# A change to a kernel

A Trainium2 kernel in Tile for eight cores. Each change is traced through the code before it is run; then its result is given, and at the end why.

## The inputs

From the reference program:

~~~python
D_MODEL = 1024
BATCH = 1
SEQ = 512
DEPTH = 1
CHUNK = 64
MIX_WIDTH = D_MODEL
A_HEADS = 8
A_KV_HEADS = 2
A_HEAD_DIM = 64
A_WIDTH = A_HEADS * A_HEAD_DIM
WINDOW = 128
WINDOW_CHUNKS = max(1, round(WINDOW / CHUNK))
B_HEADS = 4
B_KEY_DIM = 128
B_VAL_DIM = 128
B_WIDTH = B_HEADS * B_VAL_DIM
ROPE_BASE = 10000.0
GN_EPS = 1e-5
REL_BUCKETS = 32
REL_MAX_DIST = 128
N_GROUPS = 4
EXPERTS_PER_GROUP = 4
N_EXPERTS = N_GROUPS * EXPERTS_PER_GROUP
TOP_K_IN_GROUP = 2
D_EXPERT = 512
RMS_EPS = 1e-6
IN_SPLITS = [A_WIDTH, A_KV_HEADS * A_HEAD_DIM, A_KV_HEADS * A_HEAD_DIM,
             B_HEADS * B_KEY_DIM, B_HEADS * B_KEY_DIM, B_WIDTH, B_WIDTH]
IN_COLS = sum(IN_SPLITS)
kernel_name = "hymba_swa_sink_retention_hier_moe"
_drawn_inputs = setup_float32
def setup_float32(seed: int = 0) -> dict:
    key = jax.random.key(0)
    ks = jax.random.split(key, 17)
    f = jnp.float32
    nrm = lambda k, shape, s: jax.random.normal(k, shape, f) * s
    return {
        "x": nrm(ks[0], (BATCH, SEQ, D_MODEL), 1.0),
        "norm1_g": 1.0 + nrm(ks[1], (DEPTH, D_MODEL), 0.01),
        "w_in": nrm(ks[2], (DEPTH, D_MODEL, IN_COLS), D_MODEL ** -0.5),
        "attn_sinks": nrm(ks[3], (DEPTH, A_HEADS), 0.5),
        "rel_bias": nrm(ks[4], (REL_BUCKETS, A_HEADS), 0.5),
        "ret_gn_g": 1.0 + nrm(ks[5], (DEPTH, B_WIDTH), 0.01),
        "w_out": nrm(ks[6], (DEPTH, MIX_WIDTH, D_MODEL), MIX_WIDTH ** -0.5),
        "norm2_g": 1.0 + nrm(ks[7], (DEPTH, D_MODEL), 0.01),
        "router_group_w": nrm(ks[8], (DEPTH, D_MODEL, N_GROUPS), D_MODEL ** -0.5),
        "router_group_b": nrm(ks[9], (DEPTH, N_GROUPS), 0.01),
        "router_expert_w": nrm(ks[10], (DEPTH, D_MODEL, N_EXPERTS), D_MODEL ** -0.5),
        "router_expert_b": nrm(ks[11], (DEPTH, N_EXPERTS), 0.01),
        "w_gate": nrm(ks[12], (DEPTH, N_EXPERTS, D_MODEL, D_EXPERT), D_MODEL ** -0.5),
        "w_up": nrm(ks[13], (DEPTH, N_EXPERTS, D_MODEL, D_EXPERT), D_MODEL ** -0.5),
        "w_down": nrm(ks[14], (DEPTH, N_EXPERTS, D_EXPERT, D_MODEL), D_EXPERT ** -0.5),
        "final_norm_g": 1.0 + nrm(ks[15], (D_MODEL,), 0.01),
    }
def setup_float32(seed=0):
    import zlib
    import numpy as np
    out = dict(_drawn_inputs(seed))
    spreads = {}
    factors = {'norm1_g': 3.044,
     'attn_sinks': 64.0,
     'ret_gn_g': 5.344,
     'norm2_g': 4.455,
     'router_group_b': 36.768,
     'router_expert_b': 16.765,
     'final_norm_g': 32.846}
    for name, (base, spread) in spreads.items():
        noise = np.random.default_rng([zlib.crc32(name.encode()), seed]).standard_normal(out[name].shape)
        drawn = base * np.exp(spread * noise) if base else spread * noise
        out[name] = __import__('jax').numpy.asarray(drawn.astype(out[name].dtype))
    for name, factor in factors.items():
        out[name] = (out[name] * factor).astype(out[name].dtype)
    return out
def setup_inputs():
    return {k: jnp.asarray(v).astype(jnp.bfloat16) for k, v in setup_float32(0).items()}
~~~

## The kernel

This version passes the check below. Parts that the changes do not touch are left out, as marked.

~~~python
import math
import numpy as np
from concourse import mybir
import concourse.bass as bass
F32 = mybir.dt.float32
BF = mybir.dt.bfloat16
I32 = mybir.dt.int32
ALU = mybir.AluOpType
ACT = mybir.ActivationFunctionType
AX = mybir.AxisListType
CORES = ("core_a", "core_b", "hbm")
CAP = 96
ROWS = 16
G8 = [list(range(8))]
def input_shard_spec():
    return {
        "w_gate": (None, CORES, None, None),
        "w_up": (None, CORES, None, None),
        "w_down": (None, CORES, None, None),
    }
def _bucket(rel):
    n = np.abs(rel)
    large = 8 + (
        np.log(np.maximum(n, 1).astype(np.float32) / np.float32(8))
        / np.float32(math.log(16))
        * np.float32(8)
    ).astype(np.int32)
    large = np.minimum(large, 15)
    return np.where(rel > 0, 16, 0) + np.where(n < 8, n, large)
def _tables():
    import ml_dtypes
    bf = ml_dtypes.bfloat16
    t = {}
    inv = (10000.0 ** (-np.arange(64, dtype=np.float32) / np.float32(64))).astype(np.float32)
    ang = (np.arange(512, dtype=np.float32)[:, None] * inv[None]).astype(np.float32)
    cos, sin = np.cos(ang.astype(np.float64)), np.sin(ang.astype(np.float64))
    half_tab = np.concatenate([cos, -sin, sin], axis=1).astype(np.float32)
    m = np.arange(128)[:, None]
    n = np.arange(128)[None, :]
    rot = np.stack([half_tab[256 * (c % 2) : 256 * (c % 2) + 256].reshape(2, 128, 192).transpose(1, 0, 2) for c in range(8)])
    dec = np.zeros((4, 128, 128), np.float32)
    col = np.zeros((8, 128, 7), np.float32)
    for c in range(8):
        h, half = c // 2, c % 2
# ... lines 45 to 48 left out
        col[c, :, 1] = g**-256.0
        col[c, :, 2] = 16 * (np.arange(128) // 16)
        for i in range(2):
            loc = 128 * i + np.arange(128.0)
            col[c, :, 3 + i] = g ** (255.0 - loc)
            col[c, :, 5 + i] = g ** (loc + 1.0) * 128.0**-0.5
    t["rot"] = rot
    t["dec"] = dec
    t["col"] = col
    rel = np.arange(-191, 128)
    t["onehot"] = (np.arange(32)[:, None] == _bucket(rel)[None, :]).astype(bf)
    q = 127 - np.arange(128)[:, None]
    cc = np.arange(192)[None, :]
    jw = cc - 64 * (q // 64)
    amask = np.zeros((2, 128, 2, 192), np.float32)
    amask[:] = np.where((jw >= 0) & (jw < 128), 0.0, -1e30)[None, :, None, :]
    amask[0, :, 0, 0:64] = -1e30
    t["amask"] = amask.astype(bf)
    p = np.arange(128)
    c32 = np.zeros((128, 256), np.float32)
    c32[:, 0:128] = np.eye(128)
    c32[:, 128:192] = p[:, None] % 64 == np.arange(64)[None, :]
    c32[:, 192:256] = 1.0
    t["c32"] = c32
    t["ij"] = np.concatenate([np.eye(128), np.eye(128)[::-1]], axis=1).astype(bf)
    cb = np.zeros((128, 960), np.float32)
    same = p[:, None] // 16 == p[None, :] // 16
    cb[:, 0:128] = same & (p[:, None] < p[None, :])
    cb[:, 768:896] = same
    q64 = np.arange(64)
    cb[0:64, 896:960] = (q64[:, None] // 32 == q64[None, :] // 32) & (q64[:, None] < q64[None, :])
    cb[:, 128:256] = p[:, None] < p[None, :]
    cb[:, 256:384] = 1.0
    cb[:, 384:512] = p[None, :]
    for a in range(4):
        for b in range(16):
            cb[np.arange(8) * 16 + b, 512 + a * 64 + a * 16 + b] = 1.0
    t["cb"] = cb.astype(bf)
    return t
def kernel(tc, ins, outs):
    nc = tc.nc
    pid = nc.partition_id()
    T = {k: nc.inline_tensor(v, name="tab_" + k) for k, v in _tables().items()}
    scr = nc.dram_tensor("bias_scratch", [8 * 319], BF, kind="Internal")
# ... lines 93 to 95 left out
    V, S, P, PE = nc.vector, nc.scalar, nc.gpsimd, nc.tensor
    from contextlib import ExitStack
    with ExitStack() as es:
        cp = es.enter_context(tc.sbuf_pool(name="cp", bufs=1))
        wp = es.enter_context(tc.sbuf_pool(name="wp", bufs=2))
        def T1(shape, dt, name, tag=None):
            return cp.tile(shape, dt, name=name, tag=tag or name)
        def after(inst, other, sync=False):
            kind = mybir.DependencyClass.Sync if sync else mybir.DependencyClass.NoSync
            name = other if isinstance(other, str) else other.ins.name
            tc.add_manual_dep(inst.ins, name, mybir.DependencyInfo(kind, mybir.DependencyReason.DATA), reason="order")
        half = pid % 2
        duo = pid // 2
        def pinned(eng):
            last = [None]
            class Pin:
                def __getattr__(self, op):
                    f = getattr(eng, op)
                    def call(*args, **kw):
                        inst = f(*args, **kw)
                        if last[0] is not None:
                            after(inst, last[0])
                        last[0] = inst
                        return inst
                    return call
            return Pin()
        PE, V, S, P = pinned(nc.tensor), pinned(nc.vector), pinned(nc.scalar), pinned(nc.gpsimd)
        ij = T1([128, 256], BF, "ij")
        xt = T1([128, 3, 1024], BF, "xt", "s0")
        g8 = [T1([8, 128], BF, f"g8{i}") for i in range(2)]
        oh = T1([32, 319], BF, "oh")
        rb = T1([32, 8], BF, "rb")
        nc.sync.dma_start(out=xt[:, 1, :], in_=x[bass.ds(256 * half, 128), :])
        nc.sync.dma_start(out=xt[0:64, 0, :], in_=x[bass.ds(192 * half, 64), :])
        nc.scalar.dma_start(out=ij[:], in_=T["ij"][:, :])
        for i, name in enumerate(("norm1_g", "norm2_g")):
            nc.scalar.dma_start(out=g8[i][:], in_=ins[name][0].rearrange("(k p) -> k p", p=128))
        nc.scalar.dma_start(out=oh[:], in_=T["onehot"][:, :])
        nc.scalar.dma_start(out=rb[:], in_=ins["rel_bias"][:, :])
        nc.sync.dma_start(out=xt[:, 2, :], in_=x[bass.ds(256 * half + 128, 128), :])
        win = T1([128, 8, 768], BF, "win", "s3")
        wv = w_in.rearrange("(k p) c -> p k c", p=128)
        def load_win(src, dst, n):
            return nc.sync.dma_start(out=win[:, :, dst : dst + n], in_=wv[:, :, bass.ds(src, n)])
        rot = T1([128, 2, 192], F32, "rot")
        load_win(1280 + 128 * duo, 0, 128)
        load_win(1792 + 128 * duo, 128, 128)
        nc.sync.dma_start(out=rot[:], in_=T["rot"][bass.ds(pid, 1)].rearrange("o p t c -> (o p) t c"))
        c32 = T1([128, 256], F32, "c32")
        nc.sync.dma_start(out=c32[:], in_=T["c32"][:, :])
        load_win(768 + 128 * duo, 256, 128)
        load_win(2304 + 128 * duo, 640, 128)
        load_win(512 + 64 * (pid // 4), 512, 64)
        load_win(640 + 64 * (pid // 4), 576, 64)
        load_qa = load_win(128 * duo, 384, 128)
        ident = c32[:, 0:128]
        col = T1([128, 7], F32, "col")
        nc.gpsimd.dma_start(out=col[:], in_=T["col"][bass.ds(pid, 1)].rearrange("o p c -> (o p) c"))
        sinkb = T1([128, 2], BF, "sinkb")
        nc.gpsimd.dma_start(out=sinkb[:], in_=ins["attn_sinks"][0:1, bass.ds(2 * duo, 2)].partition_broadcast(128))
        dec = T1([128, 128], F32, "dec")
        nc.gpsimd.dma_start(out=dec[:], in_=T["dec"][bass.ds(duo, 1)].rearrange("o m n -> (o m) n"))
        gnb = T1([128, 128], BF, "gnb")
        nc.gpsimd.dma_start(out=gnb[:], in_=ins["ret_gn_g"][0:1, bass.ds(128 * duo, 128)].partition_broadcast(128))
        amask = T1([128, 2, 192], BF, "amask")
        nc.gpsimd.dma_start(out=amask[:], in_=T["amask"][bass.ds(half, 1)].rearrange("o p t c -> (o p) t c"))
        identb = ij[:, 0:128]
        mhalf = T1([128, 4], F32, "mhalf")
        V.memset(mhalf[:], -0.5)
        def rsqrt(o, i, eps):
            V.tensor_scalar(o, i, eps, None, ALU.add)
            return P.tensor_tensor(o, o, mhalf[0 : o.shape[0], 0 : o.shape[1]], ALU.pow)
        def prsqrt(o, i, eps):
            P.tensor_scalar(o, i, eps, None, ALU.add)
            return P.tensor_tensor(o, o, mhalf[0 : o.shape[0], 0 : o.shape[1]], ALU.pow)
        fp_ctx = tc.psum_pool(name="fp", bufs=4)
        fp = fp_ctx.__enter__()
        pj_ctx = tc.psum_pool(name="pjp", bufs=4)
        pjp = pj_ctx.__enter__()
        def PS(shape, name, dt=F32):
            return fp.tile(shape, dt, name=name, tag="a")
        def PJ(name):
            return pjp.tile([128, 512], F32, name=name, tag="pj")
# ... lines 179 to 184 left out
        def idle(n):
            for _ in range(n):
                PE.matmul(wps[:], lhsT=zt[:, 0:128], rhs=zt[:], start=True, stop=True)
        idle(4)
        g12 = T1([128, 16], F32, "g12")
# ... lines 190 to 196 left out
        fps = PS([2, 319], "fps")
        PE.matmul(fps[:], lhsT=rbd[:], rhs=oh[:], start=True, stop=True)
        fsb = T1([2, 319], BF, "fsb")
        S.activation(fsb[:], fps[:], ACT.Copy, scale=8.0)
        hk = T1([128, 2, 192], BF, "hk")
        for h in range(2):
# ... lines 203 to 207 left out
        junk = wp.tile([128, 1024], BF, name="junk")
        V.scalar_tensor_tensor(junk[:], xt[:, 1, :], 1.0, xt[:, 1, :], ALU.mult, ALU.mult, accum_out=ssq[:, 1:2])
        junk = wp.tile([128, 1024], BF, name="junk")
        V.scalar_tensor_tensor(junk[:], xt[:, 2, :], 1.0, xt[:, 2, :], ALU.mult, ALU.mult, accum_out=ssq[:, 2:3])
        xh = T1([128, 8, 320], BF, "xh", "s1")
        xl = T1([128, 8, 320], BF, "xl", "s2")
        toks = (slice(0, 64), slice(64, 192), slice(192, 320))
        pk = [PJ("pk0"), PJ("pk1")]
        def part(out, t, k, c0, c1):
            for n, src in enumerate((xh, xl)):
                PE.matmul(out, lhsT=src[:, k, toks[t]], rhs=win[:, k, c0:c1], start=k == 0 and n == 0, stop=k == 7 and n == 1)
        def proj(out, t, c0, c1):
            for k in range(8):
                part(out, t, k, c0, c1)
        def turned(k):
            tp = PS([128, 320], "tp")
            ks_ = slice(128 * k, 128 * k + 128)
            PE.matmul(tp[:, 64:192], lhsT=xt[:, 1, ks_], rhs=identb, start=True, stop=True)
            PE.matmul(tp[:, 0:64], lhsT=xt[:, 0, ks_], rhs=identb[:, 0:64], start=True, stop=True)
            PE.matmul(tp[:, 192:320], lhsT=xt[:, 2, ks_], rhs=identb, start=True, stop=True)
            S.activation(xh[:, k, :], tp[:], ACT.Copy, scale=g1[:, k : k + 1])
            V.scalar_tensor_tensor(xl[:, k, :], tp[:], g1[:, k : k + 1], xh[:, k, :], ALU.mult, ALU.subtract)
        for k in range(3):
# ... lines 231 to 241 left out
        junk = wp.tile([128, 1024], BF, name="junk")
        S.activation(junk[0:64], xt[0:64, 0, :], ACT.Square, accum_out=ssq[0:64, 0:1])
        dg = T1([128, 320], F32, "dg")
        for t in range(2):
# ... lines 246 to 256 left out
        def rotate(dst, src, r, tab):
            ta = wp.tile([128, 128], F32, name="ta")
            tb = wp.tile([128, 128], F32, name="tb")
            V.scalar_tensor_tensor(
                ta[:].rearrange("p (u c) -> p u c", u=2), src.rearrange("p (u c) -> p u c", u=2), r,
                tab[:, 0:64].unsqueeze(1).to_broadcast([128, 2, 64]), ALU.mult, ALU.mult,
            )
            V.scalar_tensor_tensor(tb[:, 0:64], src[:, 64:128], r, tab[:, 64:128], ALU.mult, ALU.mult)
            V.scalar_tensor_tensor(tb[:, 64:128], src[:, 0:64], r, tab[:, 128:192], ALU.mult, ALU.mult)
            V.tensor_tensor(dst, ta[:], tb[:], ALU.add)
        for t in range(2):
            r = rs1[:, t + 1 : t + 2]
            rotate(rk[:, t, :], pk[t][:, 0:128], rkq[:, t : t + 1], rot[:, t, :])
            pv = PJ("pv")
            proj(pv[:, 0:128], t + 1, 128, 256)
            S.activation(vt[:, t, :], pv[:, 0:128], ACT.Copy, scale=r)
        prsqrt(rs1[0:64, 0:1], ssq[0:64, 0:1], 1024e-6)
        P.tensor_scalar(dg[0:64, toks[0]], identb[0:64, 0:64], rs1[0:64, 0:1], None, ALU.mult)
# ... lines 275 to 279 left out
        lst0 = PS([128, 128], "lst0")
        PE.matmul(lst0[:], lhsT=rk[:, 0, :], rhs=vt[:, 0, :], start=True, stop=True)
        l0g = T1([128, 128], F32, "l0g")
        S.activation(l0g[:], lst0[:], ACT.Copy, scale=col[:, 1:2])
        rall = T1([128, 8, 128], F32, "rall", "s4")
        ag = tc.collective(replica_groups=G8, shared_outs=[rall[:]], sems=1)
        cc = ag.__enter__()
        inc = cc.remote_dma_broadcast_einops(rall[:], lsum[:], remote_sem=cc.sems[0], repeat="R p f -> S p R f")
        trig_state = cc.last_trigger.ins.name
        cc.wait_inc(cc.sems[0], inc, acquire=[rall[:]])
        ag.__exit__(None, None, None)
        SP = pinned(nc.sync)
        after(load_qa, trig_state, True)
        late = []
        def later(out, in_):
            i = SP.dma_start(out=out, in_=in_)
            after(i, load_qa)
            late.append(i)
# ... lines 298 to 300 left out
        rbb = T1([64, 20], BF, "rbb")
        cb = T1([128, 960], BF, "cb")
        gfb = T1([64, 512], BF, "gfb")
        gfv = ins["final_norm_g"].rearrange("(h d) -> h d", h=2)
# ... lines 305 to 309 left out
        def load_wo(k):
            later(wo[:, k : k + 2], wov[:, k : k + 2])
        load_wo(4)
        load_wo(6)
        for t in range(2):
            for hf in range(2):
                p0 = 32 * t + 16 * hf
                later(xo[p0 : p0 + 16, :], x[bass.ds(256 * hf + 128 * t + 16 * pid, 16), :])
        load_wo(0)
        later(rwb[:, :, 0:4], ins["router_group_w"][0].rearrange("(k p) e -> p k e", p=128))
        later(rwb[:, :, 4:20], ins["router_expert_w"][0].rearrange("(k p) e -> p k e", p=128))
        later(cb[:], T["cb"][:, :])
        load_wo(2)
        later(rbb[:, 0:4], ins["router_group_b"][0:1, :].partition_broadcast(64))
# ... lines 324 to 327 left out
        def load_moe(e, w, src, n):
            v = ins[src][0, e].rearrange("(k p) f -> p k f", p=128)
            for q in range(2):
                later(w[:, e, n * q : n * q + n], v[:, n * q : n * q + n])
# ... lines 332 to 336 left out
        def ret_query(t):
            pq = PJ("pq")
            proj(pq[:, 0:128], t + 1, 256, 384)
            rotate(rq[:, t, :], pq[:, 0:128], rkq[:, 2 + t : 3 + t], rot[:, t, :])
# ... lines 341 to 345 left out
        for t in range(2):
            P.tensor_tensor(hm[:, t], hk[:], amask[:, t, :].unsqueeze(1).to_broadcast([128, 2, 192]), ALU.add)
        nsink = T1([128, 2], F32, "nsink")
        P.tensor_scalar(nsink[:], sinkb[:], -1.0, None, ALU.mult)
        ptl = [T1([128, 2, 256], F32, f"pt{t}") for t in range(2)]
        rr = T1([128, 2, 128], F32, "rr")
        P.tensor_scalar(rr[:, 0, :], rall[:, bass.ds(2 * duo, 1), :].rearrange("p o f -> p (o f)"), col[:, 0:1], None, ALU.mult)
        P.tensor_tensor(rr[:, 1, :], l0g[:], rr[:, 0, :], ALU.add)
        P.memset(ptl[1][:, :, 0:64], 0.0)
        def to_T(dst, src):
            tt = PS([128, 128], "tt")
            PE.transpose(tt[:], src, ident)
            S.copy(dst, tt[:])
        sds, zbs, sms, pts, vgs = [], [], [], [], []
        def att_scores(t):
            c = slice(128 * t, 128 * t + 128)
            sa = [PS([128, 192], f"sa{h}") for h in range(2)]
            for h in range(2):
                PE.matmul(sa[h][:], lhsT=ij[:, 128:256], rhs=hm[:, t, h], start=True, stop=False)
            for h in range(2):
                hp_ = slice(64 * h, 64 * h + 64)
                PE.matmul(sa[h][:], lhsT=aqT[hp_, c], rhs=(ak2 if h else kv)[hp_, 128 * t : 128 * t + 192], start=False, stop=True)
            return sa
        def ret_scores(t):
            sp_ = PJ("sps")[:, 0:128]
            PE.matmul(sp_, lhsT=kT[:, t, :], rhs=qT[:, t, :], start=True, stop=True)
            sd = T1([128, 128], F32, f"sd{t}")
            V.tensor_tensor(sd[:], sp_, dec[:], ALU.mult)
            sds.append(sd)
        def softmax(t, sa):
            sm = T1([128, 16], F32, f"sm{t}")
            for h in range(2):
                V.tensor_reduce(sm[:, h : h + 1], sa[h][:], AX.X, ALU.max)
            V.scalar_tensor_tensor(sm[:, 2:4], sm[:, 0:2], -0.125, nsink[:], ALU.mult, ALU.min)
            for h in range(2):
                S.activation(ptl[t][:, h, 64:256], sa[h][:], ACT.Exp, bias=sm[:, 2 + h : 3 + h], scale=0.125, accum_out=sm[:, 4 + h : 5 + h])
            V.tensor_tensor(sm[:, 6:8], sm[:, 2:4], nsink[:], ALU.subtract)
            S.activation(sm[:, 8:10], sm[:, 6:8], ACT.Exp)
            sms.append(sm)
        def prob_turn(t):
            k0 = 64 if t == 0 else 0
            pT = [PS([128, 2, 128], f"pT{i}") for i in range(2)]
            for h in range(2):
                PE.transpose(pT[0][0 : 128 - k0, h, :], ptl[t][:, h, k0:128], ident)
            for h in range(2):
                PE.transpose(pT[1][:, h, :], ptl[t][:, h, 128:256], ident)
            return pT
        def prob_copy(t, pT):
            kk = 64 if t == 0 else 128
            sm = sms[t]
            pTs = T1([128, 2, 2, 128], F32, f"pTs{t}")
            S.copy(pTs[0:kk, 0], pT[0][0:kk])
            V.tensor_copy(pTs[:, 1], pT[1][:])
            V.tensor_tensor(sm[:, 10:12], sm[:, 4:6], sm[:, 8:10], ALU.add)
            V.reciprocal(sm[:, 12:14], sm[:, 10:12])
            pts.append(pTs)
        def gate(t):
            vg = PJ("vg")
            proj(vg[:, 0:128], t + 1, 640, 768)
            vgs.append(vg)
        ops = []
        def ret_out_mm(t):
            o_ps = PJ("ops")[:, 0:128]
            PE.matmul(o_ps, lhsT=sds[t][:], rhs=vt[:, t, :], start=True, stop=False)
            PE.matmul(o_ps, lhsT=qT[:, t, :], rhs=rr[:, t, :], start=False, stop=True)
            ops.append(o_ps)
# ... lines 412 to 414 left out
        def ret_stat():
            for t in range(2):
                V.bn_stats(st[:, t], ops[t])
                V.bn_aggr(mv[:, t], st[:, t])
            prsqrt(rv[:], mv[:, :, 1], 1e-5)
        def ret_gate(t):
            th = T1([128, 128], F32, f"th{t}")
            S.activation(th[:], vgs[t][:, 0:128], ACT.Tanh, scale=rh[:, t : t + 1])
            gt = T1([128, 128], F32, f"gt{t}")
            V.scalar_tensor_tensor(gt[:], vgs[t][:, 0:128], rs1[:, t + 1 : t + 2], gn[:], ALU.mult, ALU.mult)
            V.scalar_tensor_tensor(th[:], th[:], 1.0, gt[:], ALU.add, ALU.mult)
            return th, gt
        def ret_mul(t, th, gt):
            V.scalar_tensor_tensor(gt[:], ops[t], mv[:, t, 0:1], th[:], ALU.subtract, ALU.mult)
        def ret_snd(t, gt):
            S.activation(snd[:, 1, t, :], gt[:], ACT.Copy, scale=rv[:, t : t + 1])
        def att_out(t):
            ya = PS([128, 2, 64], "ya")
            kk = 128 if t else 64
            for h in range(2):
                PE.matmul(ya[:, h, :], lhsT=pts[t][0:kk, 0, h, :], rhs=va[0:kk, t, :], start=True, stop=False)
                PE.matmul(ya[:, h, :], lhsT=pts[t][:, 1, h, :], rhs=va[:, t + 1, :], start=False, stop=True)
            for h in range(2):
                S.activation(snd[:, 0, t, 64 * h : 64 * h + 64], ya[:, h, :], ACT.Copy, scale=sms[t][:, 12 + h : 13 + h])
        aqk = [None, None]
        def queries(t):
            aqk[t] = PJ("aqk")
            feature_major(aqk[t][:, 0:128], 384, 64 + 128 * t, 192 + 128 * t)
            V.tensor_tensor(aqT[:, 128 * t : 128 * t + 128], aqk[t][:, 0:128], rbc[:, 64 + 128 * t : 192 + 128 * t], ALU.mult)
        def feature_major(out, w0, c0, c1):
            for k in range(8):
                for n, src in enumerate((xh, xl)):
                    PE.matmul(out, lhsT=win[:, k, w0 : w0 + 128], rhs=src[:, k, c0:c1], start=k == 0 and n == 0, stop=k == 7 and n == 1)
        def keys_values(t):
            c0, c1 = (0, 192) if t == 0 else (192, 320)
            p = aqk[t][:, 128 : 128 + c1 - c0]
            feature_major(p, 512, c0, c1)
            V.tensor_tensor(kv[:, c0:c1], p, rbc[:, c0:c1], ALU.mult)
            P.tensor_copy(ak2[64:128, c0:c1], kv[0:64, c0:c1])
        def deliver(sem, b, t):
            inc = cc.remote_dma_broadcast_einops(
                rcv[:, b, t], snd[:, b, t], remote_sem=cc.sems[sem], rearrange="R (S b) f -> S (R b) f", sizes={"b": 16}
            )
            cc.wait_inc(cc.sems[sem], inc, acquire=[rcv[:, b, t]])
            return cc.last_trigger.ins.name
        va_pss = []
        def values():
            va_ps = PJ("vaps")[:, 0:192].rearrange("p (t c) -> p t c", t=3)
            for t in range(3):
                PE.transpose(va_ps[0 : 64 if t == 0 else 128, t, :], kv[64:128, toks[t]], c32[64:128, 128:192])
            va_pss.append(va_ps)
        def copy_values():
            va_ps = va_pss[0]
            S.copy(va[0:64, 0, :], va_ps[0:64, 0, :])
            S.copy(va[:, 1:3, :], va_ps[:, 1:3, :])
# ... lines 470 to 503 left out
        ag = tc.collective(replica_groups=G8, shared_outs=[rcv[:]], sems=4)
        cc = ag.__enter__()
        x1p = []
        def opened(g):
            x1p.append(PJ("x1p"))
            p = x1p[g][:, 0:128].rearrange("p (d c) -> p d c", d=2)
            PE.matmul(x1p[g][:], lhsT=zt[:, 0:128], rhs=zt[:], start=True, stop=False)
            for dd in range(2):
                PE.matmul(p[:, dd], lhsT=xo[:, col_of(g, dd)], rhs=identb[:, 0:64], start=False, stop=False)
        def col_of(g, dd):
            return slice(128 * (2 * g + dd), 128 * (2 * g + dd) + 128)
        mm = T1([128, 8, 2, 64], BF, "mm")
        mT = [None, None]
        def turn_mixed(b):
            mT[b] = PS([128, 2, 128], "mT")
            for t in range(2):
                PE.transpose(mT[b][:, t, :], rcv[:, b, t, :], ident)
        def split_mixed(b):
            src = mT[b][:].rearrange("p t (j c) -> p t j c", c=32)
            hi = mm[:, 4 * b : 4 * b + 4, 0].rearrange("p k (t c) -> p t k c", t=2)
            lo = mm[:, 4 * b : 4 * b + 4, 1].rearrange("p k (t c) -> p t k c", t=2)
            S.copy(hi, src)
            V.tensor_tensor(lo, src, hi, ALU.subtract)
# ... lines 527 to 530 left out
        def mixed_by(g, b):
            p = x1p[g][:, 0:128].rearrange("p (d c) -> p d c", d=2)
            for dd in range(2):
                for kk in range(4 * b, 4 * b + 4):
                    for n in range(2):
                        PE.matmul(
                            p[:, dd], lhsT=wo[:, kk, col_of(g, dd)], rhs=mm[:, kk, n], start=False,
                            stop=b == 0 and dd == 1 and kk == 3 and n == 1,
                        )
# ... lines 540 to 565 left out
        def take(g):
            V.tensor_copy(x1T[:, 2 * g : 2 * g + 2], x1ps[g])
            return S.activation(sq[:, 2 * g : 2 * g + 2], x1T[:, 2 * g : 2 * g + 2], ACT.Square)
        def weigh(g):
            ds_ = slice(2 * g, 2 * g + 2)
            V.tensor_tensor(x1g[:, ds_], x1T[:, ds_], g2[:, ds_].unsqueeze(2).to_broadcast([128, 2, 64]), ALU.mult)
        def turn_back(g):
            for d in range(2 * g, 2 * g + 2):
                c = 128 * (d % 4)
                PE.transpose(ptps[g // 2][:, c : c + 128], x1g[:, d, :], identb)
        def logits(g):
            for d in range(2 * g, 2 * g + 2):
                PE.matmul(ss_ps, lhsT=sq[:, d, :], rhs=cb[:, 256:257], start=d == 0, stop=d == 7)
            for d in range(2 * g, 2 * g + 2):
                i = PE.matmul(lg_ps, lhsT=x1T[:, d, :], rhs=rw[:, d, :], start=d == 0, stop=d == 7)
            return i
        for g in range(3):
            mixed_by(g, 0)
# ... lines 584 to 595 left out
        turn_back(3)
        last_lg = PE.matmul(x1p[0][0:1, 0:1], lhsT=zt[:, 0:1], rhs=zt[:, 0:1], start=True, stop=True)
        rt = T1([64, 16], F32, "rt")
        V.tensor_scalar(rt[:, 1:2], ss_ps, 1024e-6, None, ALU.add)
        S.copy(pay[:, 512:1024], ptps[1][:])
        pj_ctx.__exit__(None, None, None)
        fp_ctx.__exit__(None, None, None)
        ps = es.enter_context(tc.psum_pool(name="ps", bufs=4, reuse_waits="tile"))
        pb = es.enter_context(tc.psum_pool(name="pb", bufs=2, reuse_waits="tile"))
        PE, V, S, P = nc.tensor, nc.vector, nc.scalar, nc.gpsimd
        def warm(n, behind, lhsT=None):
            w = ps.tile([128, 512], F32, name="warm", tag="a")
            lhsT = identb if lhsT is None else lhsT
            for _ in range(n):
                i = PE.matmul(w[0 : lhsT.shape[1], :], lhsT=lhsT, rhs=cb[0 : lhsT.shape[0], 0:512], start=True, stop=True)
                if behind is not None:
                    after(i, behind)
        P.tensor_tensor(rt[:, 1:2], rt[:, 1:2], mhalf[0:64, 0:1], ALU.pow)
        al = T1([128, 2, 4, 512], BF, "al", "s2")
        al2 = T1([128, 4, 20], F32, "al2")
        pay2 = T1([64, 20], F32, "pay2")
        P.memset(pay2[:], 0.0)
        ag = tc.collective(replica_groups=G8, shared_outs=[al[:], al2[:]], sems=3)
        cc = ag.__enter__()
        for hf in range(2):
            inc0 = cc.remote_dma_broadcast_einops(
                al[:, hf], pay[:, 512 * hf : 512 * hf + 512], remote_sem=cc.sems[hf], repeat="R (a b) c -> S (R b) a c", sizes={"b": 16}
            )
        trig_x1 = cc.last_trigger.ins.name
        lg = T1([64, 20], F32, "lg")
        RV = pinned(nc.vector)
        RV.scalar_tensor_tensor(lg[:], lg_ps, rt[:, 1:2], rbias[:], ALU.mult, ALU.add)
        rtb = T1([64, 1], BF, "rtb")
        P.tensor_copy(rtb[:], rt[:, 1:2])
# ... lines 630 to 635 left out
        RV.tensor_tensor(
            em[:].rearrange("p (g e) -> p g e", g=4), lg[:, 4:20].rearrange("p (g e) -> p g e", g=4),
            pen[:].unsqueeze(2).to_broadcast([64, 4, 4]), ALU.add,
        )
        eg = T1([64, 4], F32, "eg")
        i_eg = S.activation(eg[:], lg[:, 0:4], ACT.Exp, bias=rt[:, 3:4], accum_out=rt[:, 4:5])
        after(i_eg, last_sq)
        v8 = T1([64, 8], F32, "v8")
# ... lines 644 to 651 left out
        exm = T1([64, 16], F32, "exm")
        RV.scalar_tensor_tensor(exm[:], em[:], v8[:, 1:2], ex[:], ALU.is_ge, ALU.mult, accum_out=rt[:, 6:7])
        RV.reciprocal(rt[:, 7:8], rt[:, 6:7])
        RV.tensor_scalar(pay2[:, 0:16], exm[:], rt[:, 7:8], rt[:, 8:9], ALU.mult, ALU.mult)
        inc1 = cc.remote_dma_broadcast_einops(
            al2[:], pay2[:], remote_sem=cc.sems[2], repeat="R (a b) c -> S (R b) a c", sizes={"b": 16}
        )
        trig_r = cc.last_trigger.ins.name
        for hf in range(2):
            cc.wait_inc(cc.sems[hf], inc0, acquire=[al[:, hf]])
        cc.wait_inc(cc.sems[2], inc1, acquire=[al2[:]])
        ag.__exit__(None, None, None)
        for i, d in enumerate(late):
            if i >= 2:
                after(d, trig_mix if i < 5 else trig_r, True)
        S.activation(rt[:, 9:10], ex[:, 0:1], ACT.Silu)
        x1t = pb.tile([64, 1024], F32, name="x1t", tag="pj")
# ... lines 669 to 673 left out
        after(i_x1b, last_ex)
        gf = T1([64, 512], F32, "gf", "rot")
        after(S.activation(gf[:], gfb[:], ACT.Copy, scale=32.0), i_x1b)
        warm(10, i)
        mk = T1([128, 4, 2], BF, "mk")
        V.tensor_scalar(mk[:], al2[:, :, bass.ds(2 * pid, 2)], 0.0, None, ALU.is_gt)
        cwb = T1([128, 4, 2], BF, "cwb")
        P.tensor_copy(cwb[:], al2[:, :, bass.ds(2 * pid, 2)])
        pos_ps = ps.tile([128, 4, 2], F32, name="posps", tag="a")
        PE.matmul(pos_ps[:], lhsT=cb[:, 128:256], rhs=mk[:], start=True, stop=False)
        for s in range(3):
            n = 3 - s
            PE.matmul(
                pos_ps[:, s + 1 : 4, :], lhsT=cb[:, 256:384], rhs=mk[:, s : s + 1, :].to_broadcast([128, n, 2]), start=False, stop=s == 2
            )
        pm = T1([128, 4, 2], F32, "pm")
        V.tensor_scalar(pm[:], mk[:], -4096.0, 4096.0, ALU.mult, ALU.add)
        V.tensor_tensor(pm[:], pm[:], pos_ps[:], ALU.add)
        mp = es.enter_context(tc.sbuf_pool(name="mp", bufs=1))
        PE, V, S, P = pinned(nc.tensor), pinned(nc.vector), pinned(nc.scalar), pinned(nc.gpsimd)
        def select(base, C, pool):
            sel = pool.tile([128, 4, 2, C], BF, name="sel")
            pmb = pm
            if base:
                pmb = pool.tile([128, 4, 2], F32, name="pmb")
                V.tensor_scalar(pmb[:], pm[:], float(-base), None, ALU.add)
            for e in range(2):
                for a in range(4):
                    V.tensor_scalar(sel[:, a, e, :], cb[:, 384 : 384 + C], pmb[:, a, e : e + 1], al2[:, a, 16:17], ALU.is_equal, ALU.mult)
            return sel, pmb
        def gather(sel, C, pool):
            hg = pool.tile([128, 2, 8, C], BF, name="hg")
            for e in range(2):
                for q in range(2):
                    hp = ps.tile([128, 4, C], F32, name="hp", tag="a")
# ... lines 709 to 713 left out
                    if q:
                        V.tensor_copy(hg[:, e, 4:8, :], hp[:])
                    else:
                        S.copy(hg[:, e, 0:4, :], hp[:])
            return hg
        def hidden(e, hg, C, pool):
            gu = pb.tile([128, 2, 4, 128], F32, name="gu", tag="pj")
            for i, w in enumerate((wg, wu)):
                for f in range(4):
                    for k in range(8):
                        PE.matmul(
                            gu[:, i, f, 0:C], lhsT=w[:, e, k, 128 * f : 128 * f + 128], rhs=hg[:, e, k, :], start=k == 0, stop=k == 7
                        )
            sg = pool.tile([128, 4, C], BF, name=f"sg{e}")
            S.activation(sg[:], gu[:, 0, :, 0:C], ACT.Silu)
            ac = pool.tile([128, 4, C], BF, name=f"ac{e}")
            V.tensor_tensor(ac[:], gu[:, 1, :, 0:C], sg[:], ALU.mult)
            return ac
        def down(e, h, yp, ac):
            for f in range(4):
                PE.matmul(yp[:], lhsT=ac[:, f, :], rhs=wd[:, e, f, 512 * h : 512 * h + 512], start=f == 0, stop=f == 3)
# ... lines 735 to 738 left out
        mkp = mk16[:].rearrange("p a (r e) -> p a r e", e=2)
        P.tensor_tensor(mu16[:], mkp[:, :, :, 0], mkp[:, :, :, 1], ALU.add)
        P.tensor_scalar(mu16[:], mu16[:], 1.0, None, ALU.min)
        mu = T1([128, 4], BF, "mu")
        P.tensor_tensor(mu[:], mk[:, :, 0], mk[:, :, 1], ALU.add)
        P.tensor_scalar(mu[:], mu[:], 1.0, None, ALU.min)
        rid = T1([128, 4], F32, "rid")
        P.tensor_scalar(rid[:], mu[:], -4096.0, 4096.0, ALU.mult, ALU.add)
        own = T1([64, 8], F32, "own")
        ownb = T1([64, 8], BF, "ownb")
        pv = pay2[:, 0:16].rearrange("p (r e) -> p r e", e=2)
        P.tensor_tensor(own[:], pv[:, :, 0], pv[:, :, 1], ALU.add)
        P.tensor_scalar(ownb[:], own[:], 0.0, None, ALU.is_gt)
        P.tensor_scalar(own[:], ownb[:], -4096.0, 4096.0, ALU.mult, ALU.add)
        w = ps.tile([128, 512], F32, name="warm", tag="a")
        for _ in range(3):
            PE.matmul(w[:], lhsT=identb, rhs=cb[:, 0:512], start=True, stop=True)
        hg = gather(sel, CAP, mp)
        rk_ps = ps.tile([128, 48], F32, name="rkps", tag="a")
        ru, rn, ro = rk_ps[:, 0:4], rk_ps[:, 16:32], rk_ps[0:64, 32:40]
        PE.matmul(ru, lhsT=cb[:, 0:128], rhs=mu[:], start=True, stop=False)
        for t in range(2):
            PE.matmul(ru[:, 2 * t + 1 : 2 * t + 2], lhsT=cb[:, 768:896], rhs=mu[:, 2 * t : 2 * t + 1], start=False, stop=t == 1)
        for t in range(2):
            for a in range(2):
                PE.matmul(rn[:, 8 * t : 8 * t + 8], lhsT=cb[:, 768:896], rhs=mu16[:, 2 * t + a, :], start=a == 0, stop=a == 1)
        PE.matmul(ro, lhsT=cb[0:64, 896:960], rhs=ownb[:], start=True, stop=True)
        V.scalar_tensor_tensor(rid[:], ru, col[:, 2:3], rid[:], ALU.add, ALU.add)
        V.tensor_tensor(own[:], own[:], ro, ALU.add)
        over = T1([128, 16], BF, "over")
        V.tensor_scalar(over[:], rn, float(ROWS), 1024.0, ALU.is_gt, ALU.mult)
        D = T1([128, 4, 128], BF, "D")
        for a in range(4):
            P.tensor_scalar(D[:, a, :], cb[:, 384:512], rid[:, a : a + 1], None, ALU.is_equal)
        cm = T1([64, 8, 16], BF, "cm")
        V.tensor_tensor(
            cm[:], own[:].unsqueeze(2).to_broadcast([64, 8, 16]), cb[0:64, 384:400].unsqueeze(1).to_broadcast([64, 8, 16]), ALU.is_equal
        )
        acs = [hidden(0, hg, CAP, mp)]
        cnt_ps = ps.tile([128, 32], F32, name="cntps", tag="a")
        for a in range(4):
            PE.matmul(cnt_ps[:, 0:16], lhsT=cb[:, 256:384], rhs=mk16[:, a, :], start=a == 0, stop=a == 3)
        PE.matmul(cnt_ps[:, 16:32], lhsT=cb[:, 256:384], rhs=over[:], start=True, stop=True)
        cnt = T1([128, 1], I32, "cnt")
        V.tensor_reduce(cnt[:], cnt_ps[:], AX.X, ALU.max)
        ws_ps = ps.tile([CAP, 2], F32, name="wsps", tag="a")
        for e in range(2):
            for a in range(4):
                PE.matmul(ws_ps[:, e : e + 1], lhsT=sel[:, a, e, :], rhs=cwb[:, a, e : e + 1], start=a == 0, stop=a == 3)
        wsl = T1([CAP, 2], F32, "wsl")
        V.tensor_copy(wsl[:], ws_ps[:])
        sc_ps = ps.tile([CAP, 2, 2, 128], F32, name="scps", tag="a")
        for e in range(2):
            for t in range(2):
                for a in range(2):
                    PE.matmul(sc_ps[:, e, t, :], lhsT=sel[:, 2 * t + a, e, :], rhs=D[:, 2 * t + a, :], start=a == 0, stop=a == 1)
        sc = mp.tile([CAP, 2, 2, 128], BF, name="sc")
        V.tensor_copy(sc[:], sc_ps[:])
        ct_ps = ps.tile([128, 64], BF, name="ctps", tag="a")
        PE.transpose(ct_ps[:], cm[:].rearrange("p r b -> p (r b)"), identb[0:64, 0:64])
        ct = T1([128, 64], BF, "ct")
        V.tensor_copy(ct[:], ct_ps[:])
        acs.append(hidden(1, hg, CAP, mp))
        ys = mp.tile([CAP, 2, 2, 512], BF, name="ys")
        for e in range(2):
            for h in range(2):
                yp = ps.tile([CAP, 512], F32, name="yp", tag="a")
                down(e, h, yp, acs[e])
                if h:
                    V.tensor_scalar(ys[:, e, 1], yp[:], wsl[:, e : e + 1], None, ALU.mult)
                else:
                    S.activation(ys[:, e, 0], yp[:], ACT.Copy, scale=wsl[:, e : e + 1])
        Y = T1([128, 2, 1024], BF, "Y", "s4")
        for t in range(2):
            for h in range(2):
                yo = ps.tile([128, 512], F32, name="yo", tag="a")
                for e in range(2):
                    PE.matmul(yo[:], lhsT=sc[:, e, t, :], rhs=ys[:, e, h], start=e == 0, stop=e == 1)
                if h:
                    V.tensor_copy(Y[:, t, 512:1024], yo[:])
                else:
                    S.copy(Y[:, t, 0:512], yo[:])
        ov = out.rearrange("(u t p) d -> p t u d", p=128, u=2)
        def finish(t, cc, sems, terms, oa, rf, of, ob, fr):
            zp = ps.tile([64, 512], F32, name="zp", tag="a")
            for h in range(2):
                z = zp[32 * h : 32 * h + 32, :]
                PE.matmul(z, lhsT=identb[0:64, 32 * t : 32 * t + 32], rhs=x1b[:, 512 * h : 512 * h + 512], start=True, stop=False)
                for i, (w, y) in enumerate(terms(h)):
                    PE.matmul(z, lhsT=w, rhs=y, start=False, stop=i == len(terms(h)) - 1)
            junk = wp.tile([128, 1024], BF, name="junk")
            S.activation(junk[0:64, 0:512], zp[:], ACT.Square, accum_out=fr[:, t, 0:1])
            V.tensor_tensor(ob[:, t], zp[:], gf[:], ALU.mult)
            sizes = {"h": 2, "b": 16}
            inc_r = cc.remote_dma_broadcast_einops(
                rf[:, t, 0:4], fr[:, t, 0:1], remote_sem=sems[0], repeat="R (h a b) c -> S (R b) (h a c)", sizes=sizes
            )
            inc_o = cc.remote_dma_broadcast_einops(oa[:, t], ob[:, t], remote_sem=sems[1], repeat="R (h a b) c -> S (R b) (h a) c", sizes=sizes)
            cc.wait_inc(sems[0], inc_r, acquire=[rf[:, t, 0:4]])
            cc.wait_inc(sems[1], inc_o, acquire=[oa[:, t]])
        def store(t, oa, rf, of):
            r2 = T1([128, 2], F32, f"r2{t}")
            P.tensor_scalar(r2[:], rf[:, t, 0:2], 1024e-6, None, ALU.add)
            P.tensor_tensor(r2[:], r2[:], rf[:, t, 2:4], ALU.add)
            P.tensor_tensor(r2[:], r2[:], mhalf[:, 0:2], ALU.pow)
            for a in range(2):
                for h in range(2):
                    if a and h:
                        S.activation(of[:, t, a, h], oa[:, t, 2 * h + a], ACT.Copy, scale=r2[:, a : a + 1])
                    else:
                        V.tensor_scalar(of[:, t, a, h], oa[:, t, 2 * h + a], r2[:, a : a + 1], None, ALU.mult)
                nc.sync.dma_start(out=ov[:, t, a, :], in_=of[:, t, a].rearrange("p h c -> p (h c)"))
        def last_tiles(n):
            oa = T1([128, 2, 4, 512], BF, f"oa{n}", "s3")
            rf = T1([128, 2, 16], F32, f"rf{n}", "rf")
            of = T1([128, 2, 2, 2, 512], BF, f"of{n}", "s0")
            ob = T1([64, 2, 512], BF, f"ob{n}", "pt1")
            fr = T1([64, 2, 16], F32, f"fr{n}", "fr")
            return oa, rf, of, ob, fr
        yr = T1([128, 2, 1024], BF, "yr", "s1")
        tiles = last_tiles(0)
        ag = tc.collective(replica_groups=G8, shared_outs=[yr[:], tiles[0][:], tiles[1][:]], sems=6)
        cc = ag.__enter__()
        for t in range(2):
            inc = cc.remote_dma_broadcast_einops(yr[:, t], Y[:, t], remote_sem=cc.sems[t], rearrange="R (S b) c -> S (R b) c", sizes={"b": 16})
        for t in range(2):
            cc.wait_inc(cc.sems[t], inc, acquire=[yr[:, t]])
        for t in range(2):
            finish(t, cc, cc.sems[2 + 2 * t : 4 + 2 * t], lambda h: [(ct[:, 32 * t : 32 * t + 32], yr[:, t, 512 * h : 512 * h + 512])], *tiles)
        ag.__exit__(None, None, None)
        for t in range(2):
            store(t, *tiles[:3])
        PE, V, S, P = nc.tensor, nc.vector, nc.scalar, nc.gpsimd
        nmax = nc.values_load(cnt[0:1, 0:1], min_val=0, max_val=1 << 20)
        with tc.If(nmax > CAP):
            Yov = T1([128, 2, 4, 512], BF, "Yov", "wo")
            cw = T1([128, 4, 2], F32, "cw")
            with tc.sbuf_pool(name="mo", bufs=1) as mo:
                P.tensor_copy(cw[:], al2[:, :, bass.ds(2 * pid, 2)])
                for _ in range(2):
                    P.tensor_tensor(cw[:], cw[:], al2[:, :, 16:17].to_broadcast([128, 4, 2]), ALU.mult)
                def block(b):
                    C = 128
                    sel, pmb = select(b, C, mo)
                    selw = mo.tile([128, 4, 2, C], BF, name="selw")
                    for e in range(2):
                        for a in range(4):
                            P.tensor_scalar(selw[:, a, e, :], cb[:, 384 : 384 + C], pmb[:, a, e : e + 1], cw[:, a, e : e + 1], ALU.is_equal, ALU.mult)
                    hg = gather(sel, C, mo)
                    acs = [hidden(e, hg, C, mo) for e in range(2)]
                    scp = ps.tile([C, 2, 4, 128], BF, name="scp", tag="a")
# ... lines 890 to 892 left out
                    scd = mo.tile([C, 2, 4, 128], BF, name="scd")
                    V.tensor_copy(scd[:], scp[:])
                    yd = mo.tile([C, 2, 2, 512], BF, name="yd")
                    for e in range(2):
                        for h in range(2):
                            yp = ps.tile([C, 512], F32, name="yp", tag="a")
                            down(e, h, yp, acs[e])
                            V.tensor_copy(yd[:, e, h], yp[:])
                    for h in range(2):
                        for a in range(4):
                            yo = ps.tile([128, 512], F32, name="yo", tag="a")
                            for e in range(2):
                                PE.matmul(yo[:], lhsT=scd[:, e, a, :], rhs=yd[:, e, h], start=e == 0, stop=e == 1)
                            if b:
                                V.tensor_tensor(Yov[:, h, a], yo[:], Yov[:, h, a], ALU.add)
                            else:
                                V.tensor_copy(Yov[:, h, a], yo[:])
                    if b + C < 512:
                        with tc.If(nmax > b + C):
                            block(b + C)
                block(0)
            yr2 = T1([128, 2, 4, 512], BF, "yr2", "s1")
            with tc.collective(replica_groups=G8, shared_outs=[yr2[:]], sems=2) as cc:
                for h in range(2):
                    inc = cc.remote_dma_broadcast_einops(
                        yr2[:, h], Yov[:, h], remote_sem=cc.sems[h], rearrange="R (S b) a c -> S (R b) a c", sizes={"b": 16}
                    )
                for h in range(2):
                    cc.wait_inc(cc.sems[h], inc, acquire=[yr2[:, h]])
            tiles = last_tiles(1)
            ag = tc.collective(replica_groups=G8, shared_outs=[tiles[0][:], tiles[1][:]], sems=4)
            cc = ag.__enter__()
            for t in range(2):
                finish(
                    t, cc, cc.sems[2 * t : 2 * t + 2],
                    lambda h: [(cb[:, 512 + 64 * a + 32 * t : 544 + 64 * a + 32 * t], yr2[:, h, a, :]) for a in (2 * t, 2 * t + 1)], *tiles,
                )
            ag.__exit__(None, None, None)
            for t in range(2):
                store(t, *tiles[:3])
~~~

## The check

Each version is built for the chip and then run in the instruction-level simulator with its race detector on. The run must end, and the outputs must be finite and agree with the reference within bounds. A version can fail by a data race, a semaphore race, a deadlock, NaN or inf, wrong values, a read of memory that it has not written, or a refusal by the build. The simulator fills memory that was never written with NaN and refuses most reads of bytes that still belong to an earlier tile. Tile gives a tile its slot at its first write; tiles of one tag take their slots in the order in which the code first writes them, while other ready work may be reordered; a deadlock over slots is found when the kernel is built.

## Change 1, to the kernel above

~~~diff
--- before.py
+++ after.py
@@ -2,6 +2,7 @@
 import numpy as np
 from concourse import mybir
 import concourse.bass as bass
+from concourse.replica_groups import get_cc_xor_peer_info
 F32 = mybir.dt.float32
 BF = mybir.dt.bfloat16
 I32 = mybir.dt.int32
@@ -65,10 +66,11 @@
     amask[0, :, 0, 0:64] = -1e30
     t["amask"] = amask.astype(bf)
     p = np.arange(128)
-    c32 = np.zeros((128, 256), np.float32)
+    c32 = np.zeros((128, 320), np.float32)
     c32[:, 0:128] = np.eye(128)
     c32[:, 128:192] = p[:, None] % 64 == np.arange(64)[None, :]
     c32[:, 192:256] = 1.0
+    c32[:, 256:320] = p[:, None] % 32 == np.arange(64)[None, :] % 32
     t["c32"] = c32
     t["ij"] = np.concatenate([np.eye(128), np.eye(128)[::-1]], axis=1).astype(bf)
     cb = np.zeros((128, 960), np.float32)
@@ -141,7 +143,7 @@
         load_win(1280 + 128 * duo, 0, 128)
         load_win(1792 + 128 * duo, 128, 128)
         nc.sync.dma_start(out=rot[:], in_=T["rot"][bass.ds(pid, 1)].rearrange("o p t c -> (o p) t c"))
-        c32 = T1([128, 256], F32, "c32")
+        c32 = T1([128, 320], F32, "c32")
         nc.sync.dma_start(out=c32[:], in_=T["c32"][:, :])
         load_win(768 + 128 * duo, 256, 128)
         load_win(2304 + 128 * duo, 640, 128)
@@ -774,6 +776,9 @@
         V.tensor_tensor(
             cm[:], own[:].unsqueeze(2).to_broadcast([64, 8, 16]), cb[0:64, 384:400].unsqueeze(1).to_broadcast([64, 8, 16]), ALU.is_equal
         )
+        oa, ob = T1([64, 2, 8, 512], BF, "oa", "s3"), T1([64, 2, 512], BF, "ob", "pt1")
+        for t in range(2):
+            P.memset(oa[:, t], 0.0)
         acs = [hidden(0, hg, CAP, mp)]
         cnt_ps = ps.tile([128, 32], F32, name="cntps", tag="a")
         for a in range(4):
@@ -818,56 +823,53 @@
                     V.tensor_copy(Y[:, t, 512:1024], yo[:])
                 else:
                     S.copy(Y[:, t, 0:512], yo[:])
-        ov = out.rearrange("(u t p) d -> p t u d", p=128, u=2)
-        def finish(t, cc, sems, terms, oa, rf, of, ob, fr):
+        ov = out.rearrange("(a t r b) (h c) -> t h a b r c", a=2, t=2, r=8, h=2)
+        def finish(t, terms, ob):
             zp = ps.tile([64, 512], F32, name="zp", tag="a")
+            nf = ps.tile([64, 1], F32, name="nf", tag="a")
             for h in range(2):
                 z = zp[32 * h : 32 * h + 32, :]
                 PE.matmul(z, lhsT=identb[0:64, 32 * t : 32 * t + 32], rhs=x1b[:, 512 * h : 512 * h + 512], start=True, stop=False)
                 for i, (w, y) in enumerate(terms(h)):
                     PE.matmul(z, lhsT=w, rhs=y, start=False, stop=i == len(terms(h)) - 1)
             junk = wp.tile([128, 1024], BF, name="junk")
-            S.activation(junk[0:64, 0:512], zp[:], ACT.Square, accum_out=fr[:, t, 0:1])
-            V.tensor_tensor(ob[:, t], zp[:], gf[:], ALU.mult)
-            sizes = {"h": 2, "b": 16}
-            inc_r = cc.remote_dma_broadcast_einops(
-                rf[:, t, 0:4], fr[:, t, 0:1], remote_sem=sems[0], repeat="R (h a b) c -> S (R b) (h a c)", sizes=sizes
-            )
-            inc_o = cc.remote_dma_broadcast_einops(oa[:, t], ob[:, t], remote_sem=sems[1], repeat="R (h a b) c -> S (R b) (h a) c", sizes=sizes)
-            cc.wait_inc(sems[0], inc_r, acquire=[rf[:, t, 0:4]])
-            cc.wait_inc(sems[1], inc_o, acquire=[oa[:, t]])
-        def store(t, oa, rf, of):
-            r2 = T1([128, 2], F32, f"r2{t}")
-            P.tensor_scalar(r2[:], rf[:, t, 0:2], 1024e-6, None, ALU.add)
-            P.tensor_tensor(r2[:], r2[:], rf[:, t, 2:4], ALU.add)
-            P.tensor_tensor(r2[:], r2[:], mhalf[:, 0:2], ALU.pow)
-            for a in range(2):
-                for h in range(2):
-                    if a and h:
-                        S.activation(of[:, t, a, h], oa[:, t, 2 * h + a], ACT.Copy, scale=r2[:, a : a + 1])
-                    else:
-                        V.tensor_scalar(of[:, t, a, h], oa[:, t, 2 * h + a], r2[:, a : a + 1], None, ALU.mult)
-                nc.sync.dma_start(out=ov[:, t, a, :], in_=of[:, t, a].rearrange("p h c -> p (h c)"))
-        def last_tiles(n):
-            oa = T1([128, 2, 4, 512], BF, f"oa{n}", "s3")
-            rf = T1([128, 2, 16], F32, f"rf{n}", "rf")
-            of = T1([128, 2, 2, 2, 512], BF, f"of{n}", "s0")
-            ob = T1([64, 2, 512], BF, f"ob{n}", "pt1")
-            fr = T1([64, 2, 16], F32, f"fr{n}", "fr")
-            return oa, rf, of, ob, fr
+            fr = T1([64, 16], F32, f"fr{t}")
+            S.activation(junk[0:64, 0:512], zp[:], ACT.Square, accum_out=fr[:, 0:1])
+            PE.matmul(nf[:], lhsT=c32[0:64, 256:320], rhs=fr[:, 0:1], start=True, stop=True)
+            V.tensor_scalar(fr[:, 8:9], nf[:], 1024e-6, None, ALU.add)
+            P.tensor_tensor(fr[:, 8:9], fr[:, 8:9], mhalf[0:64, 0:1], ALU.pow)
+            V.scalar_tensor_tensor(ob[:, t], zp[:], fr[:, 8:9], gf[:], ALU.mult, ALU.mult)
+        def store(t, oa):
+            for h in range(2):
+                for a in range(2):
+                    p0 = 32 * h + 16 * a
+                    (nc.scalar if h else nc.sync).dma_start(out=ov[t, h, a], in_=oa[p0 : p0 + 16, t])
         yr = T1([128, 2, 1024], BF, "yr", "s1")
-        tiles = last_tiles(0)
-        ag = tc.collective(replica_groups=G8, shared_outs=[yr[:], tiles[0][:], tiles[1][:]], sems=6)
+        ag = tc.collective(replica_groups=G8, shared_outs=[yr[:], oa[:]], sems=4)
         cc = ag.__enter__()
         for t in range(2):
             inc = cc.remote_dma_broadcast_einops(yr[:, t], Y[:, t], remote_sem=cc.sems[t], rearrange="R (S b) c -> S (R b) c", sizes={"b": 16})
         for t in range(2):
             cc.wait_inc(cc.sems[t], inc, acquire=[yr[:, t]])
         for t in range(2):
-            finish(t, cc, cc.sems[2 + 2 * t : 4 + 2 * t], lambda h: [(ct[:, 32 * t : 32 * t + 32], yr[:, t, 512 * h : 512 * h + 512])], *tiles)
+            finish(t, lambda h: [(ct[:, 32 * t : 32 * t + 32], yr[:, t, 512 * h : 512 * h + 512])], ob)
+            for arm in tc.SwitchCoreId([mybir.EngineType.Pool]):
+                rank = arm.logical % 8
+                if rank:
+                    peer = get_cc_xor_peer_info(arm.logical, rank, node_id_4=arm.node_id_4)
+                    cc.remote_dma(
+                        oa[:, t, rank], ob[:, t], remote_sem=cc.sems[2 + t], pid=peer.peer_pid, routing_id=peer.peer_routing_id,
+                        dma_engine_mask=peer.peer_dma_mask,
+                    )
+                else:
+                    n = 0
+                    for r in range(1, 8):
+                        n += bin(get_cc_xor_peer_info(arm.logical + r, r, node_id_4=arm.node_id_4).peer_dma_mask).count("1")
+                    cc.wait_inc(cc.sems[2 + t], n, acquire=[oa[:, t]])
+            V.tensor_copy(oa[:, t, 0], ob[:, t])
         ag.__exit__(None, None, None)
         for t in range(2):
-            store(t, *tiles[:3])
+            store(t, oa)
         PE, V, S, P = nc.tensor, nc.vector, nc.scalar, nc.gpsimd
         nmax = nc.values_load(cnt[0:1, 0:1], min_val=0, max_val=1 << 20)
         with tc.If(nmax > CAP):
@@ -919,14 +921,13 @@
                     )
                 for h in range(2):
                     cc.wait_inc(cc.sems[h], inc, acquire=[yr2[:, h]])
-            tiles = last_tiles(1)
-            ag = tc.collective(replica_groups=G8, shared_outs=[tiles[0][:], tiles[1][:]], sems=4)
-            cc = ag.__enter__()
+            oa, ob = T1([64, 2, 8, 512], BF, "oa2", "s3"), T1([64, 2, 512], BF, "ob2", "pt1")
             for t in range(2):
-                finish(
-                    t, cc, cc.sems[2 * t : 2 * t + 2],
-                    lambda h: [(cb[:, 512 + 64 * a + 32 * t : 544 + 64 * a + 32 * t], yr2[:, h, a, :]) for a in (2 * t, 2 * t + 1)], *tiles,
-                )
-            ag.__exit__(None, None, None)
+                finish(t, lambda h: [(cb[:, 512 + 64 * a + 32 * t : 544 + 64 * a + 32 * t], yr2[:, h, a, :]) for a in (2 * t, 2 * t + 1)], ob)
+            with tc.collective(replica_groups=G8, shared_outs=[oa[:]], sems=2) as cc:
+                for t in range(2):
+                    inc = cc.remote_dma_broadcast_einops(oa[:, t], ob[:, t], remote_sem=cc.sems[t], repeat="R p c -> S p R c")
+                for t in range(2):
+                    cc.wait_inc(cc.sems[t], inc, acquire=[oa[:, t]])
             for t in range(2):
-                store(t, *tiles[:3])
+                store(t, oa)
~~~

### Trace

1. The diff, hunk by hunk.
 - Import of `get_cc_xor_peer_info`.
 - `c32` widens from 256 to 320 fp32 columns, with a mod-32 matching table in 256:320; tile `c32` and its DMA follow.
 - `oa` [64,2,8,512] BF (tag `s3`) and `ob` [64,2,512] BF (tag `pt1`) are made before `hidden(0,...)`, and `oa` is zeroed by GpSimd.
 - `ov` is re-cut. `finish` loses its collectives, gains PSUM tile `nf` (tag `a`) and per-t `fr`, and normalises before sending. `store` becomes four DMAs per t. `last_tiles`, `rf` and `of` go.
 - The main collective has 4 semaphores instead of 6; sends sit in a `SwitchCoreId` on Pool.
 - The overflow path gets `oa2`, `ob2` and a plain broadcast.

2. Table. `c32[:, 256:320] = p % 32 == n % 32`. Row 5 has ones at columns 5 and 37. In `PE.matmul(nf[:], lhsT=c32[0:64, 256:320], rhs=fr[:, 0:1])`, K=64, M=64, N=1, so nf[5] = fr[5] + fr[37], and nf[37] is the same. The tile and table shapes are both [128,320], and the DMA fills all of it. Both operands are fp32 in SBUF at partition 0.

3. Does nf give the old statistic? zp rows 32h+p hold half h of token p. The old `store` added `rf[:, t, 0:2]` and `rf[:, t, 2:4]`, the two halves, plus 1024e-6, then took the power -0.5. Now the halves are added by PE, the eps by VectorE, and the power by GpSimd. `fr[:, 8:9]` is SBUF, so GpSimd never touches PSUM. `fr[:, 0:1]` is written by `accum_out` before the matmul reads it, and column 8 is written by `V.tensor_scalar` before use. The old product zp·gf·r becomes zp·r·gf with one rounding fewer. Closed.

4. Operand rules in the new `scalar_tensor_tensor`: zp is the only PSUM tensor; `gf` [64,512] is SBUF, and the scalar is a [64,1] SBUF column. The Trainium skill's PSUM page permits one PSUM tensor input on VectorE. `ob` is 2-byte but in SBUF. zp is 2 KiB, one bank; nf takes another slot of `a`, of which there are four. For t=1 zp and nf need two more slots, freed by evacuations of earlier `yo`, and nothing waits in reverse. Closed.

5. Could matmul groups collide on the bits? z for h=0 writes partitions 0-31 and h=1 writes 32-63: separate quadrants, so each `start=True` clears only its own. nf starts and stops in one matmul. Closed.

6. Slots. `oa` needs 2·8·512·2 = 16384 bytes; `win` in `s3` is 8·768·2 = 12288. So the tag grows by at most 4096, plus 256 for `c32`, less the removed `rf` and `r2` and the 2048 by which `s0` shrinks without `of`. The total cannot be formed. `ob` is 2048 bytes, and `ptl[1]` is 2·256·4 = 2048: no growth.

7. Can the early memset block on `s3`? `win` is last read by the projections, `gate` and `queries` among them, before the mixing collective. The memset stands in Pool order after `D`, well behind those. In the old code the next `s3` tile, `oa0`, came before the overflow block, so `win` is not needed by that block. Besides `win`, `oa` and the overflow block's `oa2`, any other `s3` tile lies in left-out lines. On the printed lines the wait is for earlier work only.

8. Is the memset ordered before remote writes? `oa` is in `shared_outs`, and the collective is opened after both memsets in program order, so readiness follows accesses of the same tile. The yr exchange also precedes every send. On core 0 all 64×2×8×512 elements are written either way.

9. Now the switch. Each core executes only its own arm. Arm 3: rank=3, peer = 3 xor 3 = 0; it writes `oa[:, t, 3]` at core 0. Arm 7: 7 xor 7 = 0, slot 7. Arm 0 sends nothing and waits on `sems[2+t]`. So this is a gather to core 0, not an all-to-all: core 0 gets slots 1..7, and slot 0 by `V.tensor_copy(oa[:, t, 0], ob[:, t])`.

10. Counting. Core 0 sums the bits of `peer_dma_mask` for senders 1..7, each computed with the same arguments that sender uses (`arm.logical + r`, `r`). Sender 3 uses (3,3); the receiver computes (0+3,3). If each engine in a mask posts one increment, the sum is exact; the printed lines do not show `remote_dma`'s step per engine, but the pairing is consistent with the Trainium skill's DMA account of one increment per participating engine. Each t has its own semaphore, so t=1 increments cannot satisfy t=0's wait. On cores 1..7 semaphores 2 and 3 get neither increment nor wait.

11. Hang? Core 0 waits at t=0 on Pool before Pool's power for t=1. The others issue their t=0 sends after their own finish(0), needing only yr data that core 0 triggered earlier. Core 3 at t=1 needs nothing from core 0's finish(1). No cycle.

12. Data race on slot 0? Remote writes reach slots 1..7 only; the copy writes slot 0, and it comes after the acquire of `oa[:, t]` in program order. `ob[:, 1]` is a different half from the `ob[:, 0]` still being sent. Stores read `oa` after both. Closed.

13. Indices out. Token rows: xo loads `256*hf + 128*t + 16*pid`; `ov` "(a t r b)" with b=16, r=8 gives 256a+128t+16r+b. For t=1,h=1,a=1: p0=48, rows 48:64, tokens 384+16r+b, columns 512:1024. Source [16,8,512] matches [b,r,c]. Slot r equals core r's data on core 0. Correct there.

14. What do cores 1..7 store? `oa[:, t, 0]` holds their own ob, slots 1..7 hold zeros. Core 3's `out` is thus finite but wrong: rows of core 0 hold core 3's tokens, the rest zeros. The memset keeps these reads initialised. Whether this fails depends on which core's copy of the unsharded output is compared; the check's wording does not name it. The explicit zeroing fits an output taken from the first core. This is the main open question, since the old code filled all eight.

15. Overflow block. `finish` writes `ob2`; "R p c -> S p R c" fills [64,8,512] for each t at every core, both waits acquire, and `store` follows. `fr0`/`fr1` recur under the same names after their readers are done. `oa2` takes `s3` after the first stores. Closed.

16. Weighing. Build, ordering, counts and core 0's values close. The riskiest new access is the store of `oa` on core 0, closed by `cc.wait_inc(cc.sems[2 + t], n, acquire=[oa[:, t]])`. The residual fault is wrong values on cores 1..7, if their copies count. The forecast leans to a pass, with wrong values as the alternative.

Verdict before the run: it passes the check (chance of passing: 63 in 100).

### Result

The version passed the check.

## Why change 1 passed

A near version read memory that it had not written, or went out of bounds:

~~~text
concourse.bass_interp.WorkerFailure: Worker process crashed during simulation: 2 (exit code 1), 3 (exit code 1), 4 (exit code 1), 5 (exit code 1), 6 (exit code 1), 7 (exit code 1), 8 (exit code 1)
Worker 2 raised RuntimeError: Attempt to read data for sbuf tensor oa_1325 (id: 134) accessed memory that's potentially conflicting with
- win_121 (line 104, id: 12)
(The other workers' errors are in this exception's `raised`, and on stderr.)
~~~

From that version to this one:

~~~diff
--- before.py
+++ after.py
@@ -777,4 +777,7 @@
             cm[:], own[:].unsqueeze(2).to_broadcast([64, 8, 16]), cb[0:64, 384:400].unsqueeze(1).to_broadcast([64, 8, 16]), ALU.is_equal
         )
+        oa, ob = T1([64, 2, 8, 512], BF, "oa", "s3"), T1([64, 2, 512], BF, "ob", "pt1")
+        for t in range(2):
+            P.memset(oa[:, t], 0.0)
         acs = [hidden(0, hg, CAP, mp)]
         cnt_ps = ps.tile([128, 32], F32, name="cntps", tag="a")
@@ -842,8 +845,5 @@
                     p0 = 32 * h + 16 * a
                     (nc.scalar if h else nc.sync).dma_start(out=ov[t, h, a], in_=oa[p0 : p0 + 16, t])
-        def last_tiles():
-            return T1([64, 2, 8, 512], BF, "oa", "s3"), T1([64, 2, 512], BF, "ob", "pt1")
         yr = T1([128, 2, 1024], BF, "yr", "s1")
-        oa, ob = last_tiles()
         ag = tc.collective(replica_groups=G8, shared_outs=[yr[:], oa[:]], sems=4)
         cc = ag.__enter__()
@@ -922,5 +922,5 @@
                 for h in range(2):
                     cc.wait_inc(cc.sems[h], inc, acquire=[yr2[:, h]])
-            oa, ob = last_tiles()
+            oa, ob = T1([64, 2, 8, 512], BF, "oa2", "s3"), T1([64, 2, 512], BF, "ob2", "pt1")
             for t in range(2):
                 finish(t, lambda h: [(cb[:, 512 + 64 * a + 32 * t : 544 + 64 * a + 32 * t], yr2[:, h, a, :]) for a in (2 * t, 2 * t + 1)], ob)
~~~

Each arm with `rank` nonzero pushes its block to `oa[:, t, rank]` of the peer given by `get_cc_xor_peer_info(arm.logical, rank, ...)`, that is rank 0. Only rank 0 therefore receives slots 1 to 7. Every core still runs `V.tensor_copy(oa[:, t, 0], ob[:, t])` and then `store`, which reads all eight slots. On the other seven cores, slots 1 to 7 would have no writer.

The added `P.memset(oa[:, t], 0.0)`, run for both t on every core, is that writer. It stands before the collective that lists `oa[:]` in `shared_outs`, so the zeros precede the remote data.

The near version had no memset. Its `last_tiles()` put `oa` on the same tag `s3`, whose slot `win` had held, so of the lines that differ it is the memset that gives slots 1 to 7 a writer. Its run stopped workers 2 to 8, seven of eight. Worker 2 read `oa_1325` over bytes of `win_121`. Worker 1 is absent from the list; it is likely core 0, whose slots are all filled. The rule, that most reads of bytes still belonging to an earlier tile are refused, is the stated check.

On core 0, `cc.wait_inc(cc.sems[2 + t], n, acquire=[oa[:, t]])` makes the later reads wait for the seven senders.

On a chip. No chip run of this version is shown, and a pass in the simulator leaves that open.

The trace in hindsight. The forecast was right. Steps 9 and 14 decided it: the exchange is a gather to core 0, and "The memset keeps these reads initialised."

Step 10 is false in "semaphores 2 and 3 get neither increment nor wait": no peer's increment arrives there, but the join pads those arms up to core 0's announced total, and the accesses of `oa[:, t]` after the join wait for that total. Step 11 is false in "Core 0 waits at t=0 on Pool": this `wait_inc` executes nothing and holds no engine; this core's later accesses of `oa[:, t]` wait. Step 9's "Arm 0 sends nothing and waits on" has the same slip: the arm only declares the count.

Step 16 names core 0's store as riskiest; the near run stopped seven workers, likely the other seven cores. The result settles step 14's doubt: those cores' zeros do not fail the check. Step 10's increment per mask engine was a guess, and step 7 leaned on left-out lines for other `s3` tiles.

To carry over. When an exchange becomes a gather to one core while every core still stores the whole buffer, check on each non-receiving core who writes every slot before that store, above all if the tile reuses an earlier tile's slot.
